# A change to a kernel

A Trainium2 kernel in Tile. Each change is traced through the code before it is run; then its result is given, and at the end why.

## The inputs

From the reference program:

~~~python
D_MODEL = 1024
BATCH = 1
SEQ = 256
DEPTH = 2
HEAD_DIM = 64
D_MIX = D_MODEL
FOX_HEADS = D_MIX // (4 * HEAD_DIM)
FOX_WIDTH = FOX_HEADS * HEAD_DIM
CONV_CH = D_MIX // 4
CONV_TAPS = 31
NSA_HEADS = D_MIX // (2 * HEAD_DIM)
NSA_WIDTH = NSA_HEADS * HEAD_DIM
NSA_KV_GROUPS = 2
NSA_HPG = NSA_HEADS // NSA_KV_GROUPS
NSA_KV_WIDTH = NSA_KV_GROUPS * HEAD_DIM
N_BRANCH = 3
CMP_LEN = 32
CMP_STRIDE = 16
CMP_HIDDEN = 256
SLC_LEN = 64
SLC_TOPK = 16
WINDOW = 512
Q_BLOCK = 128
ROPE_THETA = 500000.0
ROPE_DIM = HEAD_DIM // 4
EPS = 1e-6
NEG_INF = -1e30
FORCED_SCORE = 1e4
IN_SIZES = (FOX_WIDTH, FOX_WIDTH, FOX_WIDTH, FOX_HEADS, FOX_WIDTH,
            2 * CONV_CH, CONV_CH,
            NSA_WIDTH, NSA_KV_WIDTH, NSA_KV_WIDTH, NSA_KV_WIDTH, NSA_KV_WIDTH,
            NSA_KV_WIDTH, NSA_KV_WIDTH, NSA_HEADS * N_BRANCH, NSA_WIDTH)
D_IN = sum(IN_SIZES)
kernel_name = 'hybrid_fox_conformer_nsa'
_drawn_inputs = setup_inputs
def setup_inputs(seed: int = 0) -> dict:
    key = jax.random.key(seed)
    k = jax.random.split(key, 18)
    L = DEPTH
    def nrm(kk, shape, scale):
        return scale * jax.random.normal(kk, shape, jnp.float32)
    return {
        'x': nrm(k[0], (BATCH, SEQ, D_MODEL), 1.0),
        'norm_g': 1.0 + nrm(k[1], (L, D_MODEL), 0.02),
        'w_in': nrm(k[2], (L, D_MODEL, D_IN), D_MODEL ** -0.5),
        'fox_b': 3.0 + nrm(k[3], (L, FOX_HEADS), 0.5),
        'conv_w': nrm(k[4], (L, CONV_TAPS, CONV_CH), CONV_TAPS ** -0.5),
        'conv_b': nrm(k[5], (L, CONV_CH), 0.02),
        'conv_ln_g': 1.0 + nrm(k[6], (L, CONV_CH), 0.02),
        'conv_ln_b': nrm(k[7], (L, CONV_CH), 0.02),
        'conv_pw': nrm(k[8], (L, CONV_CH, CONV_CH), CONV_CH ** -0.5),
        'cmp_pe_k': nrm(k[9], (L, CMP_LEN, HEAD_DIM), 0.1),
        'cmp_pe_v': nrm(k[10], (L, CMP_LEN, HEAD_DIM), 0.1),
        'cmp_k_w1': nrm(k[11], (L, CMP_LEN * HEAD_DIM, CMP_HIDDEN), (CMP_LEN * HEAD_DIM) ** -0.5),
        'cmp_k_w2': nrm(k[12], (L, CMP_HIDDEN, HEAD_DIM), CMP_HIDDEN ** -0.5),
        'cmp_v_w1': nrm(k[13], (L, CMP_LEN * HEAD_DIM, CMP_HIDDEN), (CMP_LEN * HEAD_DIM) ** -0.5),
        'cmp_v_w2': nrm(k[14], (L, CMP_HIDDEN, HEAD_DIM), CMP_HIDDEN ** -0.5),
        'w_out': nrm(k[15], (L, D_MIX, D_MODEL), D_MIX ** -0.5),
        'final_g': 1.0 + nrm(k[16], (D_MODEL,), 0.02),
    }
def setup_inputs(seed=0):
    import zlib
    import numpy as np
    out = dict(_drawn_inputs(seed))
    spreads = {}
    factors = {'norm_g': 5.238,
     'conv_b': 5.06,
     'conv_ln_g': 8.0,
     'conv_ln_b': 8.0,
     'cmp_pe_k': 8.0,
     'cmp_pe_v': 3.198,
     'final_g': 2.862}
    for name, (base, spread) in spreads.items():
        noise = np.random.default_rng([zlib.crc32(name.encode()), seed]).standard_normal(out[name].shape)
        drawn = base * np.exp(spread * noise) if base else spread * noise
        out[name] = jnp.asarray(drawn.astype(out[name].dtype))
    for name, factor in factors.items():
        out[name] = (out[name] * factor).astype(out[name].dtype)
    return out
~~~

## The kernel

This version passes the check below. Parts that the changes do not touch are left out, as marked.

~~~python
import math
from contextlib import ExitStack, nullcontext
import numpy as np
import concourse.bass as bass
import concourse.tile as tile
from concourse import mybir
from concourse._compat import with_exitstack
F32 = mybir.dt.float32
F32R = mybir.dt.float32r
AF = mybir.ActivationFunctionType
ALU = mybir.AluOpType
AX = mybir.AxisListType
PS = bass.MemoryType.PSUM
L, T, DM = 2, 256, 1024
YW = 288
RAW, HILO = 6, 8
AHEAD = 4
WARM = 4, 2
LAG = 1
EPS = 1e-6
NEG = -1e30
GELU_C = math.sqrt(2.0 / math.pi)
FQ, FK, FV, FF, FG, GLU, CG = 0, 256, 512, 768, 772, 1028, 1540
NQ, NKC, NVC, NKS, NVS, NKW, NVW, NGL, NGT = 1796, 2308, 2436, 2564, 2692, 2820, 2948, 3076, 3100
HEAD_PERM = np.concatenate(
    [np.r_[j * 64:(j + 1) * 64, (4 + j) * 64:(5 + j) * 64] for j in range(4)])
def _r(a, n):
    return np.arange(a, a + n)
S_COLS = np.concatenate([
    _r(NKC, 128), _r(NVC, 128),
    _r(GLU, 128), _r(GLU + 256, 128), _r(GLU + 128, 128), _r(GLU + 384, 128),
    _r(NKW, 128), _r(NKS, 128),
    NQ + HEAD_PERM,
    _r(FQ, 256), _r(FK, 256),
    _r(FG, 256), _r(CG, 256), NGT + HEAD_PERM])
NS = len(S_COLS) // 128
A_COLS = np.concatenate([_r(NVS, 128), _r(NVW, 128), _r(NGL, 24)])
B_COLS = np.concatenate([_r(FV, 256), _r(FF, 4)])
NA, NB = len(A_COLS), len(B_COLS)
O_ROWS = np.concatenate([_r(0, 512), 512 + HEAD_PERM])
SM = {}
_o = 0
for _n, _w in (("cw", 64), ("cb", 2), ("lg", 2), ("lb", 2), ("pek", 32), ("pev", 32), ("fb", 4)):
    SM[_n] = (_o, _w)
    _o += _w
SM_N = _o
W2 = {"w2k": (0, 128), "w2v": (128, 128), "pw": (256, 512)}
W2_N = 768
CF = {}
_o = 0
for _n, _w in (("id", 128), ("ck", 256), ("sk", 256),
               ("cc", 16), ("sc", 16), ("s4", 32), ("sh", 32), ("vm", 8), ("val", 2), ("fx", 6), ("mk", 384), ("cm", 32), ("hm", 4)):
    CF[_n] = (_o, _w)
    _o += _w
CF_N = _o
def _consts():
    c = np.zeros((128, CF_N), np.float32)
    def put(n, a):
        o, w = CF[n]
        c[:, o:o + w] = a
    p = np.arange(128)
    put("id", np.eye(128))
    tri = np.zeros((128, 2, 256))
    for t in range(2):
        tri[:, t, :] = (p[:, None] + 128 * t) <= np.arange(256)[None, :]
    inv = (np.float32(500000.0) ** (-np.arange(0, 16, 2, dtype=np.float32) / np.float32(16))).astype(np.float32)
    d = p % 64
    def tables(pos):
        ang = pos.astype(np.float32)[None, :] * inv[d % 8][:, None]
        rot = (d < 16)[:, None]
        cos = np.where(rot, np.cos(ang.astype(np.float64)), 1.0)
        sin = np.where(rot, np.sin(ang.astype(np.float64)), 0.0) * np.where(d < 8, -1.0, 1.0)[:, None]
        return cos.astype(np.float32), sin.astype(np.float32)
    cos, sin = tables(np.arange(256))
    put("ck", cos)
    put("sk", sin)
    cos, sin = tables(np.arange(16) * 16 + 31)
    put("cc", cos * np.float32(0.5))
    put("sc", sin * np.float32(0.5))
    put("s4", np.tile(np.eye(32), (4, 1)))
    put("sh", np.tile(0.5 * np.eye(32), (4, 1)))
    vm = np.zeros((128, 4, 2))
    for g in range(2):
        for j in range(4):
            vm[g * 64 + j * 16:g * 64 + j * 16 + 16, j, g] = 0.5
    put("vm", vm.reshape(128, 8))
    put("val", np.stack([p >= 31, np.ones(128)], 1))
    i = p % 32
    put("fx", np.stack([i == 0, i == 1, (i == 2) | (i == 3), (i == 0) | (i == 1),
                        -1.0 * (i == 2), -1.0 * (i == 3)], 1))
    q = p[:, None]
    diag = np.where(q >= p[None, :], 0.0, NEG)
    put("mk", np.concatenate([diag, np.zeros((128, 128)), diag], 1))
    put("hm", (p[:, None] // 32) == np.arange(4)[None, :])
    n = np.arange(16)[None, :]
    put("cm", np.concatenate([np.where((16 * n + 31 <= q + 128 * t) & (n < 15), 0.0, NEG) for t in range(2)], 1))
    return c, tri.reshape(128, 512)
SWAP8 = list(range(8, 16)) + list(range(0, 8)) + list(range(16, 32))
@with_exitstack
def trunk(ctx, tc, a, out, dbg=None):
    nc = tc.nc
    ve, sc, gp, te = nc.vector, nc.scalar, nc.gpsimd, nc.tensor
    cp = ctx.enter_context(tc.tile_pool(name="cp", bufs=1))
    wp = ctx.enter_context(tc.tile_pool(name="wp", bufs=1))
    pp = ctx.enter_context(tc.tile_pool(name="pp", bufs=1, space=PS))
    dp = ctx.enter_context(tc.tile_pool(name="dp", bufs=1, space=bass.MemoryType.DRAM))
    E = mybir.EngineType
    ctx.enter_context(tc.manual_schedule(engines={E.SP, E.PE, E.Pool}))
    def psum(tag, bufs, nm):
        return pp.tile([128, 512], F32, name=nm, tag=tag, bufs=bufs)
    def pz(nm):
        return psum("z", 2, nm)
    def pscore(nm):
        return psum("s", 3, nm)
    def ppt(nm):
        return psum("pt", 2, nm)
    def po(nm):
        return psum("o", 1, nm)
    KS = ((0, 3), (3, 3), (6, 2))
    cf = cp.tile([128, CF_N], F32, name="cf")
    xs = [cp.tile([128, DM], F32, name=f"x{t}", tag="x", bufs=2) for t in range(2)]
    sms = [None] * L
    def C(n, i=None):
        o, w = CF[n]
        return cf[:, o:o + w] if i is None else cf[:, o + i:o + i + 1]
    def load_x(t):
        nc.sync.dma_start(xs[t], a["x"][t * 128:(t + 1) * 128])
    def load_sm(l):
        sms[l] = cp.tile([128, SM_N], F32, name=f"sm_{l}", tag="sm", bufs=2)
        nc.sync.dma_start(sms[l], a["sm"][l])
    S_ORDER = (2, 3, 4, 5, 12, 13, 14, 15, 6, 7, 8, 9, 0, 1, 10, 11, "w1", 16, 17, 18, 19, 20, 21, 22, 23)
    queue = []
    parts = []
    for l in range(L):
        for i, (nw, n1) in enumerate((("A", NA),) * 3 + (("B", NB),) * 3):
            k, n = KS[i % 3]
            queue.append(((nw, i % 3, l), a["w" + nw][l, :, k * n1:(k + n) * n1], n * n1))
            parts.append(((nw, i % 3, l), n * n1))
        queue.append(lambda l=l: load_sm(l))
        for i in S_ORDER:
            if i == "w1":
                for m in range(2):
                    for q in range(4):
                        queue.append((("w1", m, q, l), a["w1"][l, m, q], 1024))
                continue
            queue.append((("S", i, l), a["wS"][l, i], 1024))
            parts.append((("S", i, l), 1024))
            if i == 3:
                if l == 0:
                    queue.append(lambda: nc.sync.dma_start(cf[:, 128:], a["cf"][:, 128:]))
                queue.append((("tri", l), a["tri"], 512))
        for i in range(8):
            queue.append((("O", i, l), a["wo"][l, i // 4, i % 4], 1024))
            parts.append((("O", i, l), 1024))
    raws, split, held = {}, {}, [0]
    marks = [{}]
    def mark():
        at = {}
        for i in reversed(nc.cur_bb.bb.instructions):
            if i.engine in (E.DVE, E.Activation) and i.engine not in at and i.name not in formed:
                at[i.engine] = i
            if len(at) == 2:
                break
        marks.append(at)
    formed = set()
    def behind(engine, made):
        at = marks[-LAG].get(engine) if len(marks) >= LAG else None
        with tc.issue_after(at) if at is not None else nullcontext():
            made()
        formed.add(nc.cur_bb.bb.instructions[-1].name)
    def pump():
        while queue and (callable(queue[0]) or held[0] < RAW):
            q = queue.pop(0)
            if callable(q):
                q()
                continue
            key, src, n = q
            w = wp.tile([128, 1024], F32, name="w" + "_".join(map(str, key)), tag="raw", bufs=RAW)
            nc.sync.dma_start(w[:, :n], src)
            raws[key] = w[:, :n]
            held[0] += 1
    def used(n):
        held[0] -= n
        pump()
    def split_hi():
        key, n = parts.pop(0)
        nm = "w" + "_".join(map(str, key))
        w = raws.pop(key)
        hi = wp.tile([128, 1024], F32R, name=nm + "h", tag="hi", bufs=HILO)[:, :n]
        lo = wp.tile([128, 1024], F32R, name=nm + "l", tag="lo", bufs=HILO)[:, :n]
        behind(E.Activation, lambda: sc.copy(hi, w))
        split[key] = hi, lo
        def low():
            behind(E.DVE, lambda: ve.tensor_tensor(lo, w, hi.bitcast(F32), op=ALU.subtract))
            used(1)
        return low
    def split_next():
        if not parts or parts[0][0] not in raws:
            return False
        split_hi()()
        return True
    def need(key, ahead=AHEAD):
        while key not in split:
            assert split_next(), key
        n = sum(1 for k in split)
        while n < ahead + 1 and split_next():
            n += 1
        return split[key]
    load_x(0)
    load_x(1)
    gB = []
    def load_g(src, nm):
        g = cp.tile([128, DM], F32, name=nm, tag="gB", bufs=1)
        nc.sync.dma_start(g, bass.AP(tensor=src.tensor, offset=src.offset, ap=[[0, 128], [1, DM]]))
        gB.append(g)
    idle = cp.tile([128, 512], F32R, name="idle", tag="rr", bufs=2)
    ve.memset(idle.bitcast(F32), 1.0)
    ones = cp.tile([1, 128], F32, name="ones", tag="mx", bufs=4)
    gp.memset(ones, 1.0)
    g0 = cp.tile([128, DM], F32, name="g0", tag="gB", bufs=1)
    nc.scalar.dma_start(g0[0:1], a["norm_g"][0:1])
    nc.scalar.dma_start(cf[:, 0:128], a["cf"][:, 0:128])
    pump()
    def turn(n):
        p = po("turn")
        for i in range(n):
            te.matmul(p, idle[:, 0:128], idle, start=True, stop=True)
    turn(WARM[0])
    g0p = [pscore(f"g0p{i}") for i in range(2)]
    for i in range(2):
        te.matmul(g0p[i], ones, g0[0:1, i * 512:(i + 1) * 512], start=True, stop=True)
    turn(WARM[1])
    gB.append(None)
    ybuf = [[dp.tile([128, YW], F32, name=f"ybuf{l}{i}") for i in range(2)] for l in range(L)]
    hTh = cp.tile([128, 8, 256], F32R, name="hTh")
    hTl = cp.tile([128, 8, 256], F32R, name="hTl")
    mixh, mixl = hTh, hTl
    mhalf = cp.tile([128, 2], F32, name="mhalf")
    gp.memset(mhalf, -0.5)
    klz = [cp.tile([128, 512], F32R, name=f"klz{g}") for g in range(2)]
    kcx = [cp.tile([128, 32], F32R, name=f"kcx{g}") for g in range(2)]
    for g in range(2):
        gp.memset(klz[g][(1 - g) * 64:(2 - g) * 64].bitcast(F32), 0.0)
        gp.memset(kcx[g][(1 - g) * 64:(2 - g) * 64].bitcast(F32), 0.0)
    halves = [(slice(g * 64, (g + 1) * 64), slice((1 - g) * 64, (2 - g) * 64)) for g in range(2)]
    class Norm:
        def __init__(self, l):
            self.l = l
            self.ms = cp.tile([128, 6], F32, name=f"ms_{l}", tag="ms", bufs=2)
            self.rs = cp.tile([128, 2], F32, name=f"rs_{l}", tag="rs", bufs=2)
            self.hs = {}
        def squares(self, t, engines="sv"):
            if t not in self.hs:
                self.hs[t] = cp.tile([128, DM], F32, name=f"h{t}_{self.l}", tag="P", bufs=3)
            for i, e in enumerate(engines):
                c = slice(i * 512, (i + 1) * 512)
                h, x, ms = self.hs[t][:, c], xs[t][:, c], self.ms[:, 3 * t + i:3 * t + i + 1]
                if e == "s":
                    sc.activation(h, x, AF.Square, scale=1.0 / 32.0, accum_out=ms)
                elif e == "v":
                    ve.scalar_tensor_tensor(h, x, 1.0 / 1024.0, x, op0=ALU.mult, op1=ALU.mult, accum_out=ms)
        def rms(self, t):
            ms, r = self.ms[:, 3 * t:3 * t + 3], self.rs[:, t:t + 1]
            ve.tensor_scalar(r, ms[:, 0:1], ms[:, 1:2], EPS, op0=ALU.add, op1=ALU.add)
            gp.tensor_tensor(r, r, mhalf[:, 0:1], op=ALU.pow)
        def scale(self, t):
            h, r = self.hs[t], self.rs[:, t:t + 1]
            for i, c in enumerate((slice(0, 512), slice(512, 1024))):
                g = gB[self.l][:, c] if self.l else g0p[i]
                ve.scalar_tensor_tensor(h[:, c], xs[t][:, c], r, g, op0=ALU.mult, op1=ALU.mult)
            return h
        def norm(self, t):
            self.squares(t, "ss" if t else "sv")
            self.rms(t)
            return self.scale(t)
        def trans_hi(self, t, banks):
            h = self.hs.pop(t)
            self.ps = getattr(self, "ps", {})
            for k4 in range(2):
                p = banks[k4](f"hp{t}{k4}_{self.l}")
                for i in range(4):
                    k = k4 * 4 + i
                    te.transpose(p[:, i * 128:(i + 1) * 128], h[:, k * 128:(k + 1) * 128], C("id"))
                pv = self.ps[t, k4] = p.rearrange("p (k c) -> p k c", k=4)
                sc.copy(hTh[:, k4 * 4:k4 * 4 + 4, t * 128:(t + 1) * 128], pv)
        def trans_lo(self, t, k4):
            at = slice(k4 * 4, k4 * 4 + 4), slice(t * 128, (t + 1) * 128)
            ve.tensor_tensor(hTl[:, at[0], at[1]], self.ps.pop((t, k4)), hTh[:, at[0], at[1]].bitcast(F32),
                             op=ALU.subtract)
        def trans(self, t):
            self.trans_hi(t, (ppt, ppt))
            for k4 in range(2):
                self.trans_lo(t, k4)
    def store(t, h):
        for c in (slice(0, 512), slice(512, 1024)):
            nc.sync.dma_start(out[t * 128:(t + 1) * 128, c], h[:, c])
    def last_norm(t, cols, fin):
        ms, r, g, x = fin.ms, fin.rs[:, t:t + 1], gB[L], xs[t]
        c0, n = cols.start, cols.stop - cols.start
        if c0 == 0:
            fin.h = cp.tile([128, DM], F32, name="hlast", tag="P", bufs=3)
        h = fin.h[:, cols]
        if cols.stop < DM:
            i = 3 + (c0 > 0)
            sc.activation(h, x[:, cols], AF.Square, scale=1.0 / 32.0, accum_out=ms[:, i:i + 1])
# ... lines 306 to 311 left out
        ve.tensor_tensor(r, ms[:, 3:4], ms[:, 5:6], op=ALU.add)
        gp.tensor_tensor(r, r, mhalf[:, 0:1], op=ALU.pow)
        ve.tensor_tensor(h, x[:, cols], g[:, cols], op=ALU.mult)
        sc.mul(fin.h[:, 0:512], fin.h[:, 0:512], r)
        ve.tensor_scalar(fin.h[:, 512:], fin.h[:, 512:], r, None, op0=ALU.mult)
        store(t, fin.h)
    cur = Norm(0)
    for l in range(L):
        def nm(s):
            return f"{s}_{l}"
        w2 = [None]
        def S(n):
            if n in W2:
                o, w = W2[n]
                return w2[0][:, o:o + w]
            o, w = SM[n]
            return sms[l][:, o:o + w]
        vsw = cp.tile([128, 2, 256], F32, name=nm("vsw"), tag="vsw", bufs=1)
        fv = cp.tile([128, 2, 256], F32, name=nm("fv"), tag="fv", bufs=1)
        gl = cp.tile([128, 2, 24], F32, name=nm("gl"), tag="gl", bufs=1)
        ff = cp.tile([128, 2, 4], F32, name=nm("ff"), tag="ff", bufs=1)
# ... lines 333 to 369 left out
        def s2(i):
            return bank.pop(i // 2).rearrange("p (i t) -> p i t", i=2)
        def rope(src, cos, sin, shape, name):
            r = cp.tile([128, 512], F32, name=nm(name + "r"), tag="rr", bufs=2)
            u = cp.tile([128, 512], F32, name=nm(name + "u"), tag="ru", bufs=2)
# ... lines 375 to 384 left out
            return uv
        def masked(o, x, m, mx):
            ve.tensor_tensor_reduce(o, x, m, -1.0, 3.0e38, ALU.add, ALU.min, mx)
        def scaled(x, r):
            ve.tensor_scalar(x, x, r, None, op0=ALU.mult)
        sgt = [None]
        def gates(i):
            p = s2(16 + 2 * i)
            u = cp.tile([128, 2, 256], F32, name=nm(f"tg{i}"), tag="tg", bufs=1)
            sc.activation(u, p, AF.Tanh, scale=0.5)
            ve.scalar_tensor_tensor(sgt[0][:, 2 * i:2 * i + 2], u, 1.0, p, op0=ALU.add, op1=ALU.mult)
        def mixed(c0, n, src, scale, cols=slice(0, 256)):
            m = sgt[0][:, c0:c0 + n, cols]
            ve.scalar_tensor_tensor(m, m, scale, src, op0=ALU.mult, op1=ALU.mult)
        def mix_split(c0, n, cols=slice(0, 256)):
            m = sgt[0][:, c0:c0 + n, cols]
            h = mixh[:, c0:c0 + n, cols]
            sc.copy(h, m)
            ve.tensor_tensor(mixl[:, c0:c0 + n, cols], m, h.bitcast(F32), op=ALU.subtract)
        yc = cp.tile([128, 2, 256], F32, name=nm("yc"), tag="yc", bufs=1)
        ypad = cp.tile([128, 2, YW], F32, name=nm("ypad"), tag="xp", bufs=2)
        gp.memset(ypad[:, :, 0:30], 0.0)
        gp.memset(ypad[:, :, 286:], 0.0)
        pconv = {}
        def glu(i):
            p = s2(2 + 2 * i)
            th = cp.tile([128, 512], F32, name=nm(f"th{i}"), tag="tg", bufs=1)[:, 0:256]
            sc.activation(th, p[:, 1], AF.Tanh, scale=0.5)
            ve.scalar_tensor_tensor(ypad[:, i, 30:286], th, 1.0, p[:, 0], op0=ALU.add, op1=ALU.mult)
            y = ybuf[l][i]
            gp.dma_start(y, ypad[:, i])
            yr = cp.tile([128, 4, 284], F32, name=nm(f"yr{i}"), tag="yr", bufs=2)
            for j in range(4):
                gp.dma_start(yr[j * 32:(j + 1) * 32], bass.AP(
                    tensor=y.tensor, offset=y.offset + j, ap=[[YW, 32], [32 * YW, 4], [1, 284]]))
            pconv[i] = yr
        def taps(i):
            if i == 0:
                sgt[0] = cp.tile([128, 2, 32, 32], F32, name=nm("cw"), tag="sg", bufs=1)
            cw = sgt[0][:, i]
            behind(E.DVE, lambda: ve.tensor_tensor(
                cw, C("sh").unsqueeze(1).broadcast_to([128, 32, 32]),
                S("cw")[:, i * 32:(i + 1) * 32].unsqueeze(2).broadcast_to([128, 32, 32]), op=ALU.mult))
            pconv[i] = pconv[i], cw.rearrange("p (g q) c -> p g q c", g=4)
        def conv():
            p = pscore(nm("pcn"))
            for i in range(2):
                yr, w = pconv[i]
                for q in range(8):
                    for g in range(4):
                        te.matmul(p[g * 32:(g + 1) * 32, i * 256:(i + 1) * 256], w[:, g, q], yr[:, g, 4 * q:4 * q + 256],
                                  start=q == 0, stop=q == 7)
            sgt[0] = cp.tile([128, 8, 256], F32, name=nm("sg"), tag="sg", bufs=1)
            for i in range(2):
                sc.activation(yc[:, i], p[:, i * 256:(i + 1) * 256], AF.Identity, bias=S("cb")[:, i:i + 1])
        ln = {}
        def ln_stats():
            pt = ln["p"] = ppt(nm("lnp"))
            st = cp.tile([128, 2, 6], F32, name=nm("st"), tag="st", bufs=1)
            mv = ln["mv"] = cp.tile([128, 2, 2], F32, name=nm("mv"), tag="mv", bufs=1)
            rv = ln["rv"] = cp.tile([128, 2], F32, name=nm("rv"), tag="rv", bufs=1)
            for t in range(2):
                for c in range(2):
                    o = t * 256 + c * 128
                    te.transpose(pt[:, o:o + 128], yc[:, c, t * 128:(t + 1) * 128], C("id"))
            for t in range(2):
                ve.bn_stats(st[:, t], pt[:, t * 256:(t + 1) * 256])
                ve.bn_aggr(mv[:, t], st[:, t])
            ve.tensor_scalar(rv, mv[:, :, 1], EPS, None, op0=ALU.add)
            gp.tensor_tensor(rv, rv, mhalf[:, :2], op=ALU.pow)
            yn = ln["yn"] = cp.tile([128, 2, 256], F32, name=nm("yn"), tag="rr", bufs=2)
            for t in range(2):
                ve.tensor_scalar(yn[:, t], pt[:, t * 256:(t + 1) * 256], mv[:, t, 0:1], rv[:, t:t + 1],
                                 op0=ALU.subtract, op1=ALU.mult)
        def ln_swish():
            yn = ln["yn"]
            pn = ppt(nm("lnq"))
            for t in range(2):
                for c in range(2):
                    te.transpose(pn[:, c * 256 + t * 128:c * 256 + t * 128 + 128], yn[:, t, c * 128:(c + 1) * 128],
                                 C("id"))
            yl = cp.tile([128, 2, 256], F32, name=nm("yl"), tag="rr", bufs=2)
            yt = ln["yt"] = cp.tile([128, 2, 256], F32, name=nm("yt"), tag="ru", bufs=2)
# ... lines 468 to 472 left out
        def pointwise():
            yt = ln["yt"]
            pw = S("pw").rearrange("p (k c) -> p k c", k=2)
            pcv = ppt(nm("pcv"))
            for c in range(2):
                for k in range(2):
                    te.matmul(pcv[:, c * 256:(c + 1) * 256], pw[:, k, c * 128:(c + 1) * 128], yt[:, k],
                              start=k == 0, stop=k == 1)
            return pcv.rearrange("p (i t) -> p i t", i=2)
        gate = cp.tile([128, 2, 8, 3], F32, name=nm("gate"), tag="gate", bufs=1)
        fa = cp.tile([128, 8], F32, name=nm("fa"), tag="fa", bufs=1)
        fe = cp.tile([128, 8], F32, name=nm("fe"), tag="fe", bufs=1)
        ls = cp.tile([128, 8], F32, name=nm("ls"), tag="ls", bufs=1)
        fx = {}
        def branch_gates():
            for t in range(2):
                ve.tensor_scalar(gate[:, t].rearrange("p h b -> p (h b)"), gl[:, t, :], 1.0, 0.5,
                                 op0=ALU.add, op1=ALU.mult)
                ve.tensor_scalar(gate[:, t, :, 0], gate[:, t, :, 0], C("val", t), None, op0=ALU.mult)
        def forget():
            ffv = ff.rearrange("p t h -> p (t h)")
            lsr = cp.tile([128, 512], F32R, name=nm("lsr"), tag="ru", bufs=2)
# ... lines 495 to 499 left out
            ve.scalar_tensor_tensor(ls, ffv, 0.0, fe, op0=ALU.min, op1=ALU.subtract)
            lsb = ls.unsqueeze(2).broadcast_to([128, 8, 32])
            lsh8 = lsh.rearrange("p t h i -> p (t h) i")
            ve.tensor_copy(lsh8, lsb)
            ve.tensor_tensor(lsl.rearrange("p t h i -> p (t h) i"), lsb, lsh8.bitcast(F32), op=ALU.subtract)
        def triangle():
            fx["tri"] = cp.tile([128, 512], F32R, name=nm("tri"), tag="PT", bufs=4)
            sc.copy(fx["tri"], raws.pop(("tri", l)))
            used(1)
        def cumulate():
            pc = ppt(nm("pc"))
            for t in range(2):
                for i, x in enumerate(fx["ls"]):
                    te.matmul(pc[:, :256], x[:, t].rearrange("p h i -> p (h i)"), fx["tri"][:, t * 256:(t + 1) * 256],
                              start=t == 0 and i == 0, stop=t == 1 and i == 1)
            cc = cp.tile([128, 512], F32, name=nm("cc"), tag="rr", bufs=2)
            ch, cl = cc[:, 0:256].bitcast(F32R), cc[:, 256:512]
            sc.copy(ch, pc[:, :256])
            ve.tensor_tensor(cl, pc[:, :256], ch.bitcast(F32), op=ALU.subtract)
            fx["cc"] = ch, cl
        def bias_rows():
            ch, cl = fx["cc"]
            cLR = cp.tile([128, 512], F32R, name=nm("cLR"), tag="vbd", bufs=1)
            cL, cR = cLR[:, 0:256], cLR[:, 256:512]
            ct = cp.tile([128, 512], F32, name=nm("ct"), tag="ru", bufs=2)
# ... lines 525 to 529 left out
            cLh = [cp.tile([128, 2, 256], F32R, name=nm(f"cLh{i}"), tag=f"kh{i}", bufs=1) for i in range(2)]
# ... lines 531 to 533 left out
        def fox_q():
            fq = fx["q"] = cp.tile([128, 2, 2, 256], F32R, name=nm("fq"), tag="P", bufs=3)
            p = s2(12)
            for g, (r, r2) in enumerate(halves):
                sc.mul(fq[r, g], p[r], 0.125)
                ve.scalar_tensor_tensor(fq[r2, g], p[r], 0.125, fq[r, g].bitcast(F32), op0=ALU.mult,
                                        op1=ALU.subtract)
        def fox_k0():
            fx["k"] = cp.tile([128, 2, 2, 256], F32R, name=nm("fk"), tag="P", bufs=3)
            fx["kl"] = [cp.tile([128, 2, 256], F32R, name=nm(f"fklz{g}"), tag="xp", bufs=2) for g in range(2)]
            for g, (r, r2) in enumerate(halves):
                gp.memset(fx["kl"][g][r2].bitcast(F32), 0.0)
        def fox_k():
            fk, fklz = fx["k"], fx["kl"]
            p = s2(14)
            for g in range(2):
                sc.copy(fk[:, g], p)
            for g, (r, r2) in enumerate(halves):
                ve.tensor_tensor(fklz[g][r], p[r], fk[r, g].bitcast(F32), op=ALU.subtract)
                sc.copy(fk[r2, g], fk[r, g].bitcast(F32))
        fsb, fP, fmx, fsu, fpts = {}, {}, {}, {}, {}
        def fox_scores(h):
            i, g = h // 2, h % 2
            fq, fk, fklz, (cLh, cR) = fx["q"], fx["k"], fx["kl"], fx["c"]
            sb = fsb[h] = pscore(nm(f"fs{h}"))
            for o, n, qs in ((0, 128, slice(0, 128)), (128, 256, slice(128, 256))):
                te.matmul(sb[:, o:o + n], fq[:, g, i, qs], fk[:, g, i, 0:n], start=o == 0, stop=False)
                te.matmul(sb[:, o:o + n], fq[:, g, i, qs], fklz[g][:, i, 0:n], start=False, stop=False)
                te.matmul(sb[:, o:o + n], cLh[i][:, g, qs], cR[:, 0:n], start=False, stop=o > 0)
        BR = ((0, slice(0, 128)), (1, slice(128, 384)))
        def fox_exp(h):
            i, g = h // 2, h % 2
            if g == 0:
                fP[i] = cp.tile([128, 2, 384], F32, name=nm(f"fP{i}"), tag="P", bufs=3)
                fmx[i] = cp.tile([128, 4], F32, name=nm(f"fmx{i}"), tag="mx", bufs=4)
                fsu[i] = cp.tile([128, 4], F32, name=nm(f"fsu{i}"), tag="su", bufs=4)
            for b, cs in BR:
                c = 2 * g + b
                masked(fP[i][:, g, cs], fsb[h][:, cs], C("mk")[:, cs], fmx[i][:, c:c + 1])
                sc.activation(fP[i][:, g, cs], fP[i][:, g, cs], AF.Exp, bias=fmx[i][:, c:c + 1], scale=-1.0,
                              accum_out=fsu[i][:, c:c + 1])
        def fox_norm(i):
            ve.reciprocal(fsu[i], fsu[i])
            for g in range(2):
                for b, cs in BR:
                    scaled(fP[i][:, g, cs], fsu[i][:, 2 * g + b:2 * g + b + 1])
        def fox_trans(i):
            for g in range(2):
                pt = ppt(nm(f"fpt{i}{g}"))
                for b in range(3):
                    te.transpose(pt[:, b * 128:(b + 1) * 128], fP[i][:, g, b * 128:(b + 1) * 128], C("id"))
                PT = cp.tile([128, 512], F32, name=nm(f"fPT{i}{g}"), tag="PT", bufs=4)
                sc.copy(PT[:, :384], pt[:, :384])
                fpts[i, g] = PT
        def fox_pv():
            ofv = fx["o"] = po(nm("ofx")).rearrange("p (i t) -> p i t", i=2)
            for i in range(2):
                for c, kt in ((slice(0, 256), 0), (slice(256, 384), 1)):
                    for g in range(2):
                        vc = slice((2 * i + g) * 64, (2 * i + g) * 64 + 64)
                        te.matmul(ofv[g * 64:(g + 1) * 64, i, kt * 128:], fv[:, kt, vc], fpts[i, g][:, c],
                                  start=i == 0 and kt == 0, stop=i == 1 and kt == 1)
        kh, qs2 = [], []
        krope = {}
        def keys_rope():
            krope[0] = rope(s2(6), C("ck").unsqueeze(1).broadcast_to([128, 2, 256]),
                            C("sk").unsqueeze(1).broadcast_to([128, 2, 256]), (2, 256), "k").rearrange("p i t -> p (i t)")
        def keys_split():
            kr = krope[0]
            kh.extend(cp.tile([128, 512], F32R, name=nm(f"kh{g}"), tag=f"kh{g}", bufs=1) for g in range(2))
            for g in range(2):
                sc.copy(kh[g], kr)
            for g, (r, r2) in enumerate(halves):
                ve.tensor_tensor(klz[g][r], kr[r], kh[g][r].bitcast(F32), op=ALU.subtract)
                sc.copy(kh[g][r2], kh[g][r].bitcast(F32))
        def query(i):
            if not qs2:
                qs2.extend(cp.tile([128, 4, 256], F32R, name=nm(f"qs{g}"), tag=f"qs{g}", bufs=1) for g in range(2))
            q = rope(s2(8 + 2 * i), C("ck").unsqueeze(1).broadcast_to([128, 2, 256]),
                     C("sk").unsqueeze(1).broadcast_to([128, 2, 256]), (2, 256), f"q{i}")
            for g, (r, r2) in enumerate(halves):
                hi = qs2[g][r, 2 * i:2 * i + 2]
                sc.mul(hi, q[r], 0.125)
                ve.scalar_tensor_tensor(qs2[g][r2, 2 * i:2 * i + 2], q[r], 0.125, hi.bitcast(F32), op0=ALU.mult,
                                        op1=ALU.subtract)
        cm = {}
        def blocks():
            pkv = s2(0)
            w2[0] = cp.tile([128, W2_N], F32, name=nm("w2"), tag="w2", bufs=1)
            nc.sync.dma_start(w2[0], a["w2"][l])
            for i in range(2):
                xp = cp.tile([128, 16, 2, 16], F32, name=nm(f"xp{i}"), tag="xp", bufs=2)
                gp.memset(xp[:, :, :, 15:16], 0.0)
                pe = S(("pek", "pev")[i]).rearrange("p (j b) -> p j b", j=2)
                for g in range(2):
                    for l2 in range(2):
# ... lines 630 to 632 left out
                        ve.tensor_tensor(xp[l2 * 64:(l2 + 1) * 64, :, g, 0:15], v,
                                         pe[r, l2, :].unsqueeze(2).broadcast_to([64, 16, 15]), op=ALU.add)
                cm["x", i] = xp.rearrange("p l g n -> p l (g n)")
        def compress(i):
            ph = pscore(nm(f"ph{i}"))
            for q in range(4):
                w = raws.pop(("w1", i, q, l)).rearrange("p (k c) -> p k c", k=4)
                for j in range(4):
                    te.matmul(ph[j * 32:(j + 1) * 32, :256], cm["x", i][:, q * 4 + j, :], w[:, j, :],
                              start=q == 0, stop=q == 3)
                used(1)
            if i == 0:
                cm["part"] = cp.tile([128, 2, 256], F32, name=nm("part"), tag="tg", bufs=1)
            sc.copy(cm["part"][:, i], ph[:, :256])
        gk = cp.tile([128, 2, 32], F32, name=nm("gk"), tag="gk", bufs=1)
        gv = cp.tile([128, 4, 4, 16], F32, name=nm("gv"), tag="gv", bufs=1)
        hid = cp.tile([128, 128], F32, name=nm("hid"), tag="hid", bufs=1)
        g1 = cp.tile([128, 128], F32, name=nm("g1"), tag="g1", bufs=1)
        g2 = cp.tile([128, 128], F32, name=nm("g2"), tag="g2", bufs=1)
        def hidden():
            hT = ppt(nm("hidT"))
            for i in range(2):
                for m in range(2):
                    te.matmul(hT[:, i * 64 + m * 32:i * 64 + m * 32 + 32], cm["part"][:, i, m * 128:(m + 1) * 128],
                              C("s4"), start=True, stop=True)
            ve.tensor_copy(hid, hT[:, :128])
            ve.tensor_tensor(g1, hid, hid, op=ALU.mult)
            ve.tensor_scalar(g1, g1, 0.044715, 1.0, op0=ALU.mult, op1=ALU.add)
            ve.tensor_tensor(g1, g1, hid, op=ALU.mult)
            sc.activation(g2, g1, AF.Tanh, scale=GELU_C)
        def gelu():
            ve.scalar_tensor_tensor(gk.rearrange("p m c -> p (m c)"), g2[:, 0:64], 1.0, hid[:, 0:64],
                                    op0=ALU.add, op1=ALU.mult)
            hv = hid[:, 64:128].rearrange("p (m n) -> p m n", n=16)
            tv = g2[:, 64:128].rearrange("p (m n) -> p m n", n=16)
            ve.scalar_tensor_tensor(tv, tv, 1.0, hv, op0=ALU.add, op1=ALU.mult)
            ve.tensor_copy(gv, tv.unsqueeze(2).broadcast_to([128, 4, 4, 16]))
        def compressed_kv():
            pk = cm["pk"] = pscore(nm("pkv"))
            w2k = S("w2k").rearrange("p (m d) -> p m d", m=2)
            w2v = S("w2v").rearrange("p (m d) -> p m d", m=2)
            for g in range(2):
                for m in range(2):
                    te.matmul(pk[g * 64:(g + 1) * 64, 0:16], w2k[:, m], gk[:, m, g * 16:(g + 1) * 16],
                              start=m == 0, stop=m == 1)
            for m in range(2):
                te.matmul(pk[:, 16:80], gv[:, 2 * m:2 * m + 2].rearrange("p g j n -> p (g j n)"), w2v[:, m],
                          start=m == 0, stop=m == 1)
        def compressed():
            pk = cm["pk"]
            kc = rope(pk[:, 0:16], C("cc"), C("sc"), (16,), "kc")
            for g, (r, r2) in enumerate(halves):
                sc.copy(kcx[g][r, 0:16], kc[r])
                ve.tensor_tensor(kcx[g][r, 16:32], kc[r], kcx[g][r, 0:16].bitcast(F32), op=ALU.subtract)
                sc.copy(kcx[g][r2, 0:16], kcx[g][r, 0:16].bitcast(F32))
            vbd = cm["v"] = cp.tile([128, 4, 2, 64], F32, name=nm("vbd"), tag="vbd", bufs=1)
            ve.tensor_tensor(vbd.rearrange("p j g d -> p (j g) d"),
                             pk[:, 16:80].unsqueeze(1).broadcast_to([128, 8, 64]),
                             C("vm").unsqueeze(2).broadcast_to([128, 8, 64]), op=ALU.mult)
        sb, Ps, mxs, sus, PTs, on = {}, {}, {}, {}, {}, {}
        def scores(n, gs=(0, 1)):
            t, j = n // 4, n % 4
            qs = slice(t * 128, (t + 1) * 128)
            def qk2(o, g, k):
                te.matmul(o, qs2[g][:, j, qs], k(kh[g]), start=True, stop=False)
                te.matmul(o, qs2[g][:, j, qs], k(klz[g]), start=False, stop=True)
            if t == 0:
                p = pscore(nm(f"sw{n}"))
                for g in range(2):
                    qk2(p[:, g * 256:(g + 1) * 256].rearrange("p (b c) -> p b c", b=2), g,
                        lambda x: x.rearrange("p (b c) -> p b c", b=2)[:, :, 0:128])
                sb[n] = [[p[:, (2 * g + b) * 128:(2 * g + b + 1) * 128] for b in range(2)] for g in range(2)]
            else:
                for g in gs:
                    p = pscore(nm(f"sw{n}{g}"))
                    qk2(p, g, lambda x: x)
                    sb.setdefault(n, []).append([p[:, b * 256:(b + 1) * 256] for b in range(2)])
        def exps(n, gs=(0, 1)):
            t = n // 4
            nk = 128 * (t + 1)
            if gs[0] == 0:
                Ps[n] = cp.tile([128, 2, 2, nk], F32, name=nm(f"P{n}"), tag="P", bufs=3)
                mxs[n] = cp.tile([128, 4], F32, name=nm(f"mx{n}"), tag="mx", bufs=4)
                sus[n] = cp.tile([128, 4], F32, name=nm(f"su{n}"), tag="su", bufs=4)
            P, mx, su = Ps[n], mxs[n], sus[n]
            msk = C("mk")[:, 0:128] if t == 0 else C("mk")[:, 128:384]
            for g in gs:
                for b in range(2):
                    c = 2 * g + b
                    masked(P[:, g, b], sb[n][g][b], msk, mx[:, c:c + 1])
                    sc.activation(P[:, g, b], P[:, g, b], AF.Exp, bias=mx[:, c:c + 1], scale=-1.0,
                                  accum_out=su[:, c:c + 1])
        def norms(n):
            t, j = n // 4, n % 4
            su = sus[n]
            co = cp.tile([128, 2, 2], F32, name=nm(f"co{n}"), tag="co", bufs=4)
            ve.reciprocal(su, su)
            gt = gate[:, t].rearrange("p (g j) b -> p g j b", g=2)[:, :, j]
            sv = su.rearrange("p (g b) -> p g b", g=2)
            ve.tensor_tensor(co[:, :, 0], sv[:, :, 0], gt[:, :, 2], op=ALU.mult)
            ve.tensor_tensor(co[:, :, 1], sv[:, :, 1], gt[:, :, 1], op=ALU.mult)
            for g in range(2):
                for b in range(2):
                    scaled(Ps[n][:, g, b], co[:, g, b:b + 1])
        def trans(n):
# ... lines 738 to 740 left out
            for g in range(2):
                Pg = Ps[n][:, g].rearrange("p b c -> p (b c)")
                if t == 1 or g == 0:
                    pt = ppt(nm(f"pt{n}{g}"))
                    PT = cp.tile([128, 512], F32, name=nm(f"PT{n}{g}"), tag="PT", bufs=4)
                o = 0 if t == 1 else g * 256
                for b in range(nb):
                    te.transpose(pt[:, o + b * 128:o + (b + 1) * 128], Pg[:, b * 128:(b + 1) * 128], C("id"))
                if t == 1 or g == 1:
                    sc.copy(PT, pt)
                PTs[n].append(PT[:, o:o + nb * 128])
        def pv(n):
            t, j = n // 4, n % 4
            if j == 0:
                on[t] = po(nm(f"on{t}")).rearrange("p (j c) -> p j c", j=4)
            blk = ((0, 128), (0, 0)) if t == 0 else ((0, 128), (1, 128), (0, 0), (1, 0))
            for b, (kt, vo) in enumerate(blk):
                for g in range(2):
                    te.matmul(on[t][g * 64:(g + 1) * 64, j], vsw[:, kt, vo + g * 64:vo + g * 64 + 64],
                              PTs[n][g][:, b * 128:(b + 1) * 128], start=b == 0 and j == 0, stop=False)
        PTc = {}
        def cmp_scores(t):
            qs = slice(t * 128, (t + 1) * 128)
            p = (pz if t else ppt)(nm(f"cs{t}"))
            for g in range(2):
                for j in range(4):
                    te.matmul(p[:, (4 * g + j) * 32:(4 * g + j + 1) * 32], qs2[g][:, j, qs], kcx[g], start=True,
                              stop=True)
            pv4 = p[:, 0:256].rearrange("p (h b n) -> p h b n", h=8, b=2)
            pf = cp.tile([128, 8, 16], F32, name=nm(f"pcm{t}"), tag="pcm", bufs=2)
            cmx = cp.tile([128, 8], F32, name=nm(f"cmx{t}"), tag="cmx", bufs=2)
            csu = cp.tile([128, 8], F32, name=nm(f"csu{t}"), tag="csu", bufs=2)
            ve.tensor_tensor(pf, pv4[:, :, 0], C("cm")[:, 16 * t:16 * t + 16].unsqueeze(1).broadcast_to([128, 8, 16]),
                             op=ALU.add)
            ve.tensor_tensor(pf, pf, pv4[:, :, 1], op=ALU.add)
            ve.tensor_reduce(cmx, pf, axis=AX.X, op=ALU.max)
            ve.tensor_tensor(pf, pf, cmx.unsqueeze(2).broadcast_to([128, 8, 16]), op=ALU.subtract)
            sc.activation(pf, pf, AF.Exp)
            return pf, csu
        def cmp_norm(t, pf, csu):
            ve.tensor_reduce(csu, pf, axis=AX.X, op=ALU.add)
            ve.reciprocal(csu, csu)
            ve.tensor_tensor(csu, csu, gate[:, t, :, 0], op=ALU.mult)
            ve.tensor_tensor(pf, pf, csu.unsqueeze(2).broadcast_to([128, 8, 16]), op=ALU.mult)
        def cmp_trans(t, pf):
            pt = ppt(nm(f"ptc{t}"))
            te.transpose(pt[:, 0:128], pf.rearrange("p h n -> p (h n)"), C("id"))
            PTc[t] = cp.tile([128, 128], F32, name=nm(f"PTc{t}"), tag="PTc", bufs=1)
            sc.copy(PTc[t], pt[:, 0:128])
        def pv_cmp(t):
            for j in range(4):
                te.matmul(on[t][:, j], cm["v"][:, j].rearrange("p g d -> p (g d)"), PTc[t], start=False, stop=j == 3)
        def wo(n, k):
            return [x.rearrange("p (k c) -> p k c", k=2)[:, k % 2] for x in need(("O", 4 * n + k // 2, l))]
        def project(t, n, p, ks, c0=0, nc_=512):
            mark()
            tok, cs = slice(t * 128, (t + 1) * 128), slice(c0, c0 + nc_)
            for k in ks:
                hi, lo = wo(n, k)
                te.matmul(p[:, :nc_], mixh[:, k, tok], hi[:, cs], start=k == 0, stop=False)
                te.matmul(p[:, :nc_], mixh[:, k, tok], lo[:, cs], start=False, stop=False)
            for k in ks:
                hi, lo = wo(n, k)
                te.matmul(p[:, :nc_], mixl[:, k, tok], hi[:, cs], start=False, stop=k == 7)
        def residual(t, c, n, p):
            ve.tensor_tensor(xs[t][:, c:c + n], p[:, :n], xs[t][:, c:c + n], op=ALU.add)
        with tc.manual_schedule(engines={E.SP, E.PE, E.Pool} | ({E.DVE, E.Activation} if l == 0 else set())):
            if l == 0:
                cur.squares(0)
                cur.squares(1, "s-")
                cur.rms(0)
                cur.scale(0)
                lows = [split_hi()]
                cur.trans_hi(0, (ppt, ppt))
                cur.squares(1, "-v")
                cur.rms(1)
                cur.trans_lo(0, 0)
                lows.pop()()
                cur.scale(1)
                lows = [split_hi(), split_hi()]
                pa = [mprod(0, "A", NA, "h")]
                cur.trans_hi(1, (pscore, po))
                cur.trans_lo(0, 1)
                for f in lows:
                    f()
                lows = [split_hi() for i in range(3)]
                pa.append(mprod(1, "A", NA, "h"))
                mprod(0, "A", NA, "lt", pa[0])
                cur.trans_lo(1, 0)
                cur.trans_lo(1, 1)
                for f in lows:
                    f()
                mprod(1, "A", NA, "lt", pa[1])
                mprod(0, "B", NB)
            else:
                need(("B", 2, l), 0)
                mprod(0, "A", NA)
                mprod(0, "B", NB)
                cur.trans(1)
                mprod(1, "A", NA)
        mark()
        need(("S", 2, l), 7)
        mprod(1, "B", NB)
        s(2)
        forget()
        s(3)
        glu(0)
        triangle()
        s(4)
        branch_gates()
        s(5)
        glu(1)
        s(12)
        cumulate()
        s(13)
        fox_q()
        taps(0)
        s(14, 5)
        bias_rows()
        fox_k0()
        s(15, 6)
        fox_k()
        taps(1)
        s(6, 6)
        s(7, 6)
        for h in range(3):
            fox_scores(h)
        fox_exp(0)
        fox_exp(1)
        s(8)
        fox_scores(3)
        fox_exp(2)
# ... lines 873 to 891 left out
        gelu()
        load_g(a["norm_g"][1] if l == 0 else a["final_g"], nm("gn"))
        scores(0)
        scores(1)
# ... lines 896 to 975 left out
        p = pz(nm("pw10"))
        project(1, 0, p, range(4))
        for j in (0, 2):
            mixed(4 + j, 2, on[1][:, j:j + 2], 0.5, slice(128, 256))
            mix_split(4 + j, 2, slice(128, 256))
        h = nxt.norm(0)
        if last:
            store(0, h)
        project(1, 0, p, range(4, 8))
        for i in range(4):
            del split["O", i, l]
        if last:
            residual(1, 0, 512, p)
            last_norm(1, slice(0, 512), nxt)
            for c in (0, 256):
                p = pz(nm(f"pw1{c}"))
                project(1, 1, p, range(4), c, 256)
                project(1, 1, p, range(4, 8), c, 256)
                residual(1, 512 + c, 256, p)
                last_norm(1, slice(512 + c, 768 + c), nxt)
        else:
            need(("A", 2, l + 1), 0)
            residual(1, 0, 512, p)
            p = pz(nm("pw11"))
            project(1, 1, p, range(4))
            nxt.trans(0)
            project(1, 1, p, range(4, 8))
            residual(1, 512, 512, p)
            nxt.norm(1)
            for i in range(4, 8):
                del split["O", i, l]
        cur = nxt
def _layout(inputs):
    i = {k: np.asarray(v) for k, v in inputs.items()}
    def ktile(w, k):
        return np.ascontiguousarray(w.reshape(L, k, 128, w.shape[-1]).transpose(0, 2, 1, 3))
    w = ktile(i["w_in"], 8)
    wS = np.ascontiguousarray(w[..., S_COLS].reshape(L, 128, 8, NS, 128).transpose(0, 3, 1, 2, 4)).reshape(
        L, NS, 128, 1024)
    wA = np.ascontiguousarray(w[..., A_COLS]).reshape(L, 128, 8 * NA)
    wB = np.ascontiguousarray(w[..., B_COLS]).reshape(L, 128, 8 * NB)
    wo = ktile(i["w_out"][:, O_ROWS, :], 8).reshape(L, 128, 4, 2, 2, 512)
    wo = np.ascontiguousarray(wo.transpose(0, 4, 2, 1, 3, 5)).reshape(L, 2, 4, 128, 1024)
    w1 = np.stack([ktile(i["cmp_k_w1"], 16), ktile(i["cmp_v_w1"], 16)], 1)
    w1 = np.ascontiguousarray(w1.reshape(L, 2, 128, 4, 1024).transpose(0, 1, 3, 2, 4))
    def chan(v):
        return v.reshape(L, 2, 128).transpose(0, 2, 1)
    def pe(v):
        v = v.reshape(L, 16, 2, 64).transpose(0, 3, 2, 1).reshape(L, 64, 32)
        return np.concatenate([v, v], axis=1)
    parts = {
        "w2k": ktile(i["cmp_k_w2"], 2).reshape(L, 128, 128), "w2v": ktile(i["cmp_v_w2"], 2).reshape(L, 128, 128),
        "pw": ktile(i["conv_pw"], 2).reshape(L, 128, 512),
        "cw": np.pad(i["conv_w"], ((0, 0), (0, 1), (0, 0))).reshape(L, 8, 4, 8, 32).transpose(0, 2, 4, 3, 1).reshape(
            L, 128, 64),
        "cb": chan(i["conv_b"]), "lg": chan(i["conv_ln_g"]), "lb": chan(i["conv_ln_b"]),
        "pek": pe(i["cmp_pe_k"]), "pev": pe(i["cmp_pe_v"]),
        "fb": np.broadcast_to(i["fox_b"][:, None, :], (L, 128, 4)),
    }
    cf, tri = _consts()
    tri = tri.astype(np.float32)
    sm = np.ascontiguousarray(np.concatenate([parts[n] for n in SM], axis=2))
    w2 = np.ascontiguousarray(np.concatenate([parts[n] for n in W2], axis=2))
    return {
        "x": np.ascontiguousarray(i["x"].reshape(T, DM)), "norm_g": np.ascontiguousarray(i["norm_g"]),
        "final_g": np.ascontiguousarray(i["final_g"]), "wS": wS, "wA": wA, "wB": wB, "wo": wo, "w1": w1,
        "sm": sm, "w2": w2, "cf": cf, "tri": tri,
    }
def kernel(**inputs):
    import concourse.bacc as _bacc
    from concourse.bass_utils import run_bass_kernel_spmd as _run
    nc = _bacc.Bacc("TRN2", target_bir_lowering=False, num_devices=1)
    arrays, aps = {}, {}
    for name, v in _layout(inputs).items():
        arrays[f"in_{name}"] = v
        aps[name] = nc.dram_tensor(f"in_{name}", v.shape, mybir.dt.from_np(v.dtype), kind="ExternalInput").ap()
    out = nc.dram_tensor("out", (T, DM), F32, kind="ExternalOutput").ap()
    with tile.TileContext(nc, schedule_with_timeline_sim=True) as tc:
        trunk(tc, aps, out)
    r = _run(nc, [arrays], core_ids=[0])
    return r.results[0]["out"].reshape(1, T, DM)
~~~

## The check

Each version is built for the chip and then run in the instruction-level simulator with its race detector on. The run must end, and the outputs must be finite and agree with the reference within bounds. A version can fail by a data race, a semaphore race, a deadlock, NaN or inf, wrong values, a read of memory that it has not written, or a refusal by the build. The simulator fills memory that was never written with NaN and refuses most reads of bytes that still belong to an earlier tile. Tile gives a tile its slot at its first write; tiles of one tag take their slots in the order in which the code first writes them, while other ready work may be reordered; a deadlock over slots is found when the kernel is built.

## Change 1, to the kernel above

~~~diff
--- before.py
+++ after.py
@@ -15,7 +15,7 @@
 YW = 288
 RAW, HILO = 6, 8
 AHEAD = 4
-WARM = 4, 2
+WARM = 5, 3
 LAG = 1
 EPS = 1e-6
 NEG = -1e30
@@ -48,11 +48,12 @@
 W2_N = 768
 CF = {}
 _o = 0
-for _n, _w in (("id", 128), ("ck", 256), ("sk", 256),
+for _n, _w in (("gc", 8), ("id", 128), ("ck", 256), ("sk", 256),
                ("cc", 16), ("sc", 16), ("s4", 32), ("sh", 32), ("vm", 8), ("val", 2), ("fx", 6), ("mk", 384), ("cm", 32), ("hm", 4)):
     CF[_n] = (_o, _w)
     _o += _w
 CF_N = _o
+CF0 = 136
 def _consts():
     c = np.zeros((128, CF_N), np.float32)
     def put(n, a):
@@ -147,7 +148,7 @@
             parts.append((("S", i, l), 1024))
             if i == 3:
                 if l == 0:
-                    queue.append(lambda: nc.sync.dma_start(cf[:, 128:], a["cf"][:, 128:]))
+                    queue.append(lambda: nc.sync.dma_start(cf[:, CF0:], a["cf"][:, CF0:]))
                 queue.append((("tri", l), a["tri"], 512))
         for i in range(8):
             queue.append((("O", i, l), a["wo"][l, i // 4, i % 4], 1024))
@@ -213,22 +214,18 @@
         g = cp.tile([128, DM], F32, name=nm, tag="gB", bufs=1)
         nc.sync.dma_start(g, bass.AP(tensor=src.tensor, offset=src.offset, ap=[[0, 128], [1, DM]]))
         gB.append(g)
-    idle = cp.tile([128, 512], F32R, name="idle", tag="rr", bufs=2)
+    idle = cp.tile([128, 1], F32R, name="idle", tag="mx", bufs=4)
     ve.memset(idle.bitcast(F32), 1.0)
-    ones = cp.tile([1, 128], F32, name="ones", tag="mx", bufs=4)
-    gp.memset(ones, 1.0)
-    g0 = cp.tile([128, DM], F32, name="g0", tag="gB", bufs=1)
-    nc.scalar.dma_start(g0[0:1], a["norm_g"][0:1])
-    nc.scalar.dma_start(cf[:, 0:128], a["cf"][:, 0:128])
+    nc.scalar.dma_start(cf[:, 0:CF0], a["cf"][:, 0:CF0])
     pump()
     def turn(n):
         p = po("turn")
         for i in range(n):
-            te.matmul(p, idle[:, 0:128], idle, start=True, stop=True)
+            te.matmul(p, idle.broadcast_to([128, 128]), idle.broadcast_to([128, 512]), start=True, stop=True)
     turn(WARM[0])
     g0p = [pscore(f"g0p{i}") for i in range(2)]
-    for i in range(2):
-        te.matmul(g0p[i], ones, g0[0:1, i * 512:(i + 1) * 512], start=True, stop=True)
+    for i in range(8):
+        te.transpose(g0p[i // 4][:, i % 4 * 128:(i % 4 + 1) * 128], C("gc", i).broadcast_to([128, 128]), C("id"))
     turn(WARM[1])
     gB.append(None)
     ybuf = [[dp.tile([128, YW], F32, name=f"ybuf{l}{i}") for i in range(2)] for l in range(L)]
@@ -808,7 +805,6 @@
             if l == 0:
                 cur.squares(0)
                 cur.squares(1, "s-")
-                cur.rms(0)
                 cur.scale(0)
                 lows = [split_hi()]
                 cur.trans_hi(0, (ppt, ppt))
@@ -1034,6 +1030,7 @@
     }
     cf, tri = _consts()
     tri = tri.astype(np.float32)
+    cf[:, :8] = i["norm_g"][0].reshape(8, 128).T
     sm = np.ascontiguousarray(np.concatenate([parts[n] for n in SM], axis=2))
     w2 = np.ascontiguousarray(np.concatenate([parts[n] for n in W2], axis=2))
     return {
~~~

### Trace

1. The diff, hunk by hunk.
   - `WARM` goes from 4, 2 to 5, 3, so more dummy matmuls run into the "o" bank.
   - `CF` gains `("gc", 8)` in front, so every later constant moves by 8 columns. `CF0 = 136` is new.
   - The queued SP load of `cf` now covers `CF0:` instead of `128:`.
   - `idle` shrinks from [128,512] in tag "rr" to [128,1] in tag "mx". `ones` (tag "mx"), `g0` (tag "gB") and the `norm_g` DMA go. The ACT-queue load covers `0:CF0`.
   - `turn` uses broadcast operands. The two K=1 matmuls that filled `g0p` become eight transposes of `C("gc", i)` broadcasts.
   - `cur.rms(0)` is removed from the layer 0 head. It reads `ms[:, 0:1]` and `ms[:, 1:2]` and writes `rs[:, 0:1]`.
   - `_layout` writes `norm_g[0]` into `cf[:, :8]`.

2. Column arithmetic. "gc" takes 0 to 7 and "id" takes 8 to 135, so "ck" starts at 136 = `CF0`. The ACT load writes 0:136 and the SP load writes 136:CF_N. They are disjoint and together cover the tile. `C` and `put` both look up `CF`, so the shift reaches them all. The literal 128 in the two loads was the only hard-coded boundary in the printed lines, and both uses changed. This closes.

3. Who fills "gc"? `_consts` has no `put("gc", ...)`, so the columns begin at zero. `cf[:, :8] = i["norm_g"][0].reshape(8, 128).T` then sets column k, row p to norm_g[128k + p]. It runs after `cf, tri = _consts()` and before the dictionary is returned. The array is [128, CF_N], the left side is [128,8] and the right side is [128,8]. The bytes exist in DRAM before the load.

4. The transposes. For i=0, the input at (p, j) is g[p] for every j, so the output at (j, p) is g[p], in columns 0:128 of `g0p[0]`. For i=3 the columns are 384:512. For i=4 they are 0:128 of `g0p[1]`, holding g[512 + p]. For i=7 they are 384:512 of `g0p[1]`, holding g[896 + p]. Every row thus holds norm_g[0], the layout that `scale` reads as `g0p[i]`. Both operands are F32 in SBUF over 128 partitions, and the step-0 dimension is along the free side; dim 0 still steps one row.

5. Do four transposes in one bank disturb each other's `has_written` bits? The Trainium skill's PSUM page says that clearing touches bits and not data, and that packed transposes are fine because nothing accumulates. The columns are disjoint, and nothing accumulates into `g0p` afterwards. The wait of PE on the ACT-queue DMA comes from Tile's tracking of `cf`. This closes.

6. `turn`. The stationary operand is [128,128] and the moving operand is [128,512], both from a [128,1] F32R tile with step 0. Output is [128,512] fp32 = 2 KiB, one bank. `WARM[0]`=5 gives i=0..4 and `WARM[1]`=3 gives i=0..2, each with start and stop, and the result is never read. `ve.memset(idle.bitcast(F32), 1.0)` writes all of the column that is read. The Trainium skill does not state a refusal for a step of 0 here.

7. Slots. Tag "mx" has 4 buffers: `idle` takes the place of `ones`, and the later `fmx` and `mxs` tiles are written in order after it. The last read of `idle` is in `turn(WARM[1])`, ahead of all of them. "rr" and "gB" each lose an early occupant; the first "gB" tile is now the one from `load_g`. `gB.append(None)` still holds index 0, so `gB[1]` is the layer 1 gain. The space needed shrinks or stays the same.

8. The removed `cur.rms(0)`. Is the work done elsewhere? `rms` is
   `ve.tensor_scalar(r, ms[:, 0:1], ms[:, 1:2], EPS, ...)` then `gp.tensor_tensor(r, r, mhalf[:, 0:1], op=ALU.pow)`, with `r = self.rs[:, t:t + 1]`.
   The layer 0 calls now read: `cur.squares(0)`, `cur.squares(1, "s-")`, `cur.scale(0)`, then later `cur.rms(1)` and `cur.scale(1)`.
   `squares(0)` writes `hs[0]` and `ms[:, 0:1]`, `ms[:, 1:2]`. `squares(1, "s-")` writes `ms[:, 3:4]`. Neither writes `rs`.

9. Could `scale` compute the factor itself? It takes `h, r = self.hs[t], self.rs[:, t:t + 1]` and passes `r` as the pointer scalar of `ve.scalar_tensor_tensor(h[:, c], xs[t][:, c], r, g, ...)`. It only reads. `Norm.__init__` merely creates `rs` with `cp.tile`, no memset. `norm(t)` does call `rms`, but layer 0 does not go through `norm` on `cur`; the printed `nxt.norm(...)` calls are on another `Norm` object with its own tile.

10. Could `rms(1)` cover it? It writes column 1 only, and it is issued after `scale(0)` in code order. So `rs_0[:, 0:1]` has no writer anywhere before its read. DVE is under `manual_schedule` at layer 0, so the code order stands. Tile gives a slot at first write, and here the first access to `rs_0` is a read of a tile with no write yet.

11. What follows if the read were let through? The memory is NaN-filled, so both halves of `hs[0]` become NaN, then `trans_hi(0, ...)` carries that into `hTh` and every projection of token tile 0. That is a consequence of the unwritten read, which comes first. For token tile 1, `ms[:, 3:4]` and `ms[:, 4:5]` are both written before `rms(1)`, so that side closes.

12. Weighing. The gain transposes, the constant offsets and the tag moves hold. The missing `rms(0)` leaves `rs[:, 0:1]` unwritten at its read in `scale(0)`, certain on every schedule and early in the run. The forecast is a refusal for reading memory never written, with NaN as the less likely name for the same fault.

Verdict before the run: it reads memory that it has not written, or goes out of bounds (chance of passing: 2 in 100).

### Result

The version read memory that it had not written, or went out of bounds.

~~~text
RuntimeError: Attempt to read data for sbuf tensor rs_0_127 (id: 25) accessed memory that's uninitialized
~~~

## Trying a fix

Steps 8 to 10 found this fault: the message's `rs_0_127` is the tile `rs_0` of `Norm(0)`, whose column `rs[:, 0:1]` is read in `cur.scale(0)` with no writer once `cur.rms(0)` is gone. The repair has to supply that write after both squares of token tile 0 and before the scale.

~~~diff
--- before.py
+++ after.py
@@ -806,4 +806,5 @@
                 cur.squares(0)
                 cur.squares(1, "s-")
+                cur.rms(0)
                 cur.scale(0)
                 lows = [split_hi()]
~~~

With `cur.rms(0)` back, `rs[:, 0:1]` is written from `ms[:, 0:1]` and `ms[:, 1:2]`, both filled by `squares(0)`, and `mhalf` is set earlier. The risk is what the first stop hid: what runs behind `cur.scale(0)`, such as the use of the values that the eight transposes give, and the later tiles of tag "mx". The column offsets and the layout of `g0p` hold by steps 2 to 4, so a pass is likely. Chance of passing: 90 in 100.

The patched version passed the check.

The run confirms that writing column 0 of `rs` before `cur.scale(0)` closes the fault, and that nothing behind it stops this check; the patched version was not run on a chip. The patch cures the fault. It gives up one line of the change, the deletion of `cur.rms(0)`, and adds no order beyond what that data needs. The other hunks passed together, so none is proven alone.

## Why change 1 failed

The deciding rule comes from the code and the message: column 0 of `rs` must be written before `scale(0)` reads it, and the simulator refuses such a pointer-scalar read of uninitialised bytes. Before the change, `cur.rms(0)` between `squares` and `scale` protected the read.

On a chip (not run) the same read would take whatever bytes lie there, so token tile 0 would be normalised by an arbitrary factor in each partition.

The trace in hindsight. The forecast was right, and by the true cause. Steps 8 to 10 decided it, and they hold. Step 11's NaN spread was never reached, as the simulator stopped at the read.

Step 6 raised the step of 0 in the `idle` matmuls. The patched version keeps those operands and the eight gain transposes, so the build and simulator accept them; the chip is not run. The same pass shows no fault for this check in the column shift and tag moves of steps 2, 3, 4 and 7, taken together. Step 10's claim that nothing anywhere writes the column before its read also covers left-out lines, such as 333 to 369; the message bears it out.

To carry over. When a change deletes one call of a per-tile sequence such as `squares`, `rms`, `scale`, list the columns that call wrote and, for each that is still read, find another writer before its first read; a call for the other index that writes only its own column does not count.
